# A change to a kernel

A Trainium2 kernel in raw Bass. Each change is traced through the code before it is run; then its result is given, and at the end why.

## The inputs

From the reference program:

~~~python
D_MODEL = 1024
BATCH = 1
SEQ = 256
DEPTH = 2
N_MIXERS = 2
N_RET_LAYERS = (DEPTH + 1) // 2
N_CONV_LAYERS = DEPTH // 2
RET_HEADS = D_MODEL // 256
RET_QK_DIM = D_MODEL // RET_HEADS
RET_V_DIM = 2 * D_MODEL // RET_HEADS
RET_CHUNK = 128
ROPE_BASE = 10000.0
CONV_WIDTH = 31
FF_DIM = 7 * D_MODEL // 2
N_EXPERTS = 8
TOP_K = 2
EPS = 1e-6
kernel_name = "hybrid_retention_conformer_moe"
_drawn_inputs = setup_inputs
def setup_inputs(seed: int = 0) -> dict:
    key = jax.random.key(seed)
    ks = jax.random.split(key, 20)
    f32 = jnp.float32
    D, F, E = D_MODEL, FF_DIM, N_EXPERTS
    ret_in = 2 * RET_HEADS * RET_QK_DIM + 2 * RET_HEADS * RET_V_DIM
    ret_v = RET_HEADS * RET_V_DIM
    def nrm(k, shape, fan_in):
        return jax.random.normal(k, shape, f32) * (fan_in ** -0.5)
    def gain(k, shape):
        return 1.0 + 0.02 * jax.random.normal(k, shape, f32)
    def bias(k, shape):
        return 0.02 * jax.random.normal(k, shape, f32)
    return {
        "x": jax.random.normal(ks[0], (BATCH, SEQ, D), f32),
        "positions": jnp.broadcast_to(jnp.arange(SEQ, dtype=jnp.int32)[None, :], (BATCH, SEQ)),
        "norm_mix_g": gain(ks[1], (DEPTH, D)),
        "norm_ffn_g": gain(ks[2], (DEPTH, D)),
        "final_norm_g": gain(ks[3], (D,)),
        "ret_w_in": nrm(ks[4], (N_RET_LAYERS, D, ret_in), D),
        "ret_w_out": nrm(ks[5], (N_RET_LAYERS, ret_v, D), ret_v),
        "conv_w_pw1": nrm(ks[6], (N_CONV_LAYERS, D, 2 * D), D),
        "conv_b_pw1": bias(ks[7], (N_CONV_LAYERS, 2 * D)),
        "conv_w_dw": nrm(ks[8], (N_CONV_LAYERS, CONV_WIDTH, D), CONV_WIDTH),
        "conv_b_dw": bias(ks[9], (N_CONV_LAYERS, D)),
        "conv_ln_g": gain(ks[10], (N_CONV_LAYERS, D)),
        "conv_ln_b": bias(ks[11], (N_CONV_LAYERS, D)),
        "conv_w_pw2": nrm(ks[12], (N_CONV_LAYERS, D, D), D),
        "conv_b_pw2": bias(ks[13], (N_CONV_LAYERS, D)),
        "ffn_w_gu": nrm(ks[14], (N_RET_LAYERS, D, 2 * F), D),
        "ffn_w_down": nrm(ks[15], (N_RET_LAYERS, F, D), F),
        "moe_w_router": nrm(ks[16], (N_CONV_LAYERS, D, E), D),
        "moe_w_gu": nrm(ks[17], (N_CONV_LAYERS, E, D, 2 * F), D),
        "moe_w_down": nrm(ks[18], (N_CONV_LAYERS, E, F, D), F),
    }
def setup_inputs(seed=0):
    import zlib
    import numpy as np
    out = dict(_drawn_inputs(seed))
    spreads = {}
    factors = {'final_norm_g': 9.07,
     'conv_b_pw1': 3.942,
     'conv_ln_g': 2.844,
     'conv_ln_b': 6.661,
     'conv_b_pw2': 4.827}
    for name, (base, spread) in spreads.items():
        noise = np.random.default_rng([zlib.crc32(name.encode()), seed]).standard_normal(out[name].shape)
        drawn = base * np.exp(spread * noise) if base else spread * noise
        out[name] = __import__('jax').numpy.asarray(drawn.astype(out[name].dtype))
    for name, factor in factors.items():
        out[name] = (out[name] * factor).astype(out[name].dtype)
    return out
~~~

## The kernel

This version passes the check below. Parts that the changes do not touch are left out, as marked.

~~~python
import numpy as np
import concourse.bass as bass
from concourse import mybir
from contextlib import ExitStack
SEQ, D, P = 256, 1024, 128
TILES = SEQ // P
HEADS, DQK, DV = 4, 256, 512
FF, NE = 3584, 8
TAPS = 31
EPS = 1e-6
BANK = 512
DC = D // P
RAW, SPLIT = 6, 3
BLK = 2048
# ... lines 15 to 19 left out
B_PW2 = B_PW1 + 8
# ... lines 21 to 26 left out
HALF = P // 2
VECTOR_CHUNKS = 4
GROUPS = 2 * (DC - VECTOR_CHUNKS)
EARLY_GROUPS = 5
SHIFTS = (TAPS + 1) // 2
QUARTER = D // 4
# ... lines 33 to 37 left out
def trunk(nc, x, positions, norm_mix_g, norm_ffn_g, final_norm_g, ret_w_in, ret_w_out, conv_w_pw1,
# ... lines 39 to 43 left out
    with ctx:
        ctx.enter_context(nc.allow_non_contiguous_dma(reason="small vectors"))
        cursor = [(nc.sbuf_base + 63) // 64 * 64]
        def at(name, shape, dt, where=None):
            size = int(np.prod(shape[1:])) * 4
            off = cursor[0] if where is None else where
            if where is None:
                cursor[0] += (size + 63) // 64 * 64
            assert off + size <= nc.sbuf_usable_end, (name, off + size)
            return nc.alloc_sbuf_tensor_at(name, shape, dt, offset=off)
        raw = [at(f"raw{i}", [P, BLK], f32) for i in range(RAW)]
        whi = [at(f"whi{i}", [P, BLK], f32r) for i in range(SPLIT)]
        wlo = [at(f"wlo{i}", [P, BLK], f32r) for i in range(SPLIT)]
        res = at("res", [P, TILES, D], f32)
        z_at = cursor[0]
        z = at("z", [P, TILES, D], f32)
# ... lines 60 to 63 left out
        gains = at("gains", [P, 2, D], f32)
        mats = at("mats", [P, 6, P], f32)
        ident, earlier, ones, iota, fold, share = (mats[:, i, :] for i in range(6))
# ... lines 67 to 69 left out
        wdwT = at("wdwT", [P, TAPS * DC], f32)
        ss = at("ss", [P, 2], f32)
        group_bias = at("group_bias", [P, GROUPS], f32, cursor[0] - 32)
# ... lines 73 to 75 left out
        lnv = at("lnv", [P, 2, 2], f32)
        mhalf = at("mhalf", [P, 8], f32)
        stage_at = cursor[0]
        o_at = stage_at
        gain_rows = at("gain_rows", [DC, P], f32, o_at)
        gain_cols = at("gain_cols", [P, DC], f32, o_at + 512)
        qk = at("qk", [P, 2, TILES, D], f32, o_at)
# ... lines 83 to 95 left out
        S = at("S", [P, 2, 384], f32, r_at + 8192)
# ... lines 97 to 103 left out
        hT = at("hT", [P, 4, TILES, 2 * P], f32r, stage_at)
        hTh, hTl, hTmix = hT[:, :, :, 0:P], hT[:, :, :, P:2 * P], hT[:, :, :, HALF:HALF + P]
        sgate = at("sgate", [P, TILES, BANK], f32, stage_at + 8192)
        hid = at("hid", [P, TILES, BANK], f32, stage_at + 12288)
# ... lines 108 to 112 left out
        conv_at = stage_at + 16384
        sig_tiles = [at("sig0", [P, 2, SEQ], f32, stage_at + 8192),
# ... lines 115 to 117 left out
        unread = at("unread", [P, TILES, D], f32, conv_at + 16384)
        unread3 = at("unread3", [P, TILES, D], f32, conv_at)
        uT = at("uT", [P, VECTOR_CHUNKS, PAD + SEQ], f32, stage_at + 10240)
        most_phases = at("most_phases", [P, GROUPS - 1, PHASE], f32, gains_at)
        last_phases = at("last_phases", [P, PHASE], f32, stage_at + 14816)
        phases = [most_phases[:, g, :] for g in range(GROUPS - 1)] + [last_phases[:, :]]
        group_taps = at("group_taps", [P, GROUPS, TAPS + 1], f32, conv_at + 46208)
        group_mats = [at(f"group_mats{g}", [P, SHIFTS * P], f32, where) for g, where in enumerate(
# ... lines 126 to 131 stand in the diff
        yh = at("yh", [P, 2, D], f32r, m_at)
        yl = at("yl", [P, 2, D], f32r, m_at + 8192)
        spare = [at("spare0", [P, BLK], f32, m_at), at("spare1", [P, BLK], f32, conv_at + 8192),
                 at("spare2", [P, BLK], f32, m_at + 8192), at("spare3", [P, BLK], f32, conv_at + 16384)]
        ring = raw + spare
        onehot = at("onehot", [P, TILES, 2 * P], f32r, m_at + 16384)
# ... lines 138 to 153 left out
        zeros = at("zeros", [P, BANK], f32r, m_at + 24000)
        z_rows = nc.dram_tensor("z_rows", (SEQ + 1, D), f32, kind="Internal").ap()
        table = nc.dram_tensor("slot_table", (2 * NE * P, 1), f32, kind="Internal").ap()
        by_slot = table.rearrange("(p n) o -> p (n o)", p=P)
        xg = at("xg", [P, 4, D], f32, conv_at)
# ... lines 159 to 163 left out
        both = at("both", [P, TILES], f32, m_at + 21760)
# ... lines 165 to 170 left out
        last_yh = at("last_yh", [P, D], f32r, conv_at + 8192)
        last_yl = at("last_yl", [P, D], f32r, conv_at + 12288)
        xb0 = at("xb0", [P, DC, 2 * P], f32r, conv_at + 16384)
        xb1 = at("xb1", [P, DC, 2 * P], f32r, z_at)
        acc = at("acc", [P, D], f32, m_at + 12288)
# ... lines 176 to 180 left out
        bank = [ctx.enter_context(nc.psum_tensor(f"bank{i}", [P, BANK], f32)) for i in range(8)]
        def sem(name):
            return ctx.enter_context(nc.semaphore(name))
        arrived = [sem(f"arrived{i}") for i in range(RAW)]
        spare_in = [sem(f"spare_in{i}") for i in range(len(spare))]
        hi_done = sem("hi_done")
        lo_done = sem("lo_done")
        pe_done = sem("pe_done")
# ... lines 189 to 231 left out
        u_done = sem("u_done")
# ... lines 233 to 235 left out
        tap_done = sem("tap_done")
        tap_seq = sem("tap_seq")
        y_pe = sem("y_pe")
        pad_set = sem("pad_set")
        y_done = sem("y_done")
        mu_ps = sem("mu_ps")
        yc_done = sem("yc_done")
        sq_done = sem("sq_done")
# ... lines 244 to 250 stand in the diff
        vl_done = sem("vl_done")
        identr_done = sem("identr_done")
        hT32_done = sem("hT32_done")
        hT32b_done = sem("hT32b_done")
        lg_ps = sem("lg_ps")
        lg_max = sem("lg_max")
# ... lines 257 to 260 left out
        moe_set = sem("moe_set")
# ... lines 262 to 321 left out
        idle = wlo[SPLIT - 1][:, 0:BANK]
# ... lines 323 to 335 left out
        def home(block, six=0):
            turn_of = block - B_MOE
            if not isinstance(six, int) or not 0 <= turn_of < MOE_BLOCKS:
                return block % RAW
            return FIRST_RING[turn_of % (len(ring) if turn_of < MOE_BLOCKS - RAW else MOE_BLOCKS - RAW)]
        def user_before(block):
            return max((b for b in range(block) if home(b) == home(block)), default=-1)
        def landings(block, six=0):
            place = home(block, six)
            split_in_two = sum(home(b) == place for b in range(B_PW1, min(B_PW2, block + 1)))
            if isinstance(six, int) and block < B_MOE + MOE_BLOCKS:
                return sum(home(b) == place for b in range(block + 1)) + split_in_two
            count = block // RAW + 1 + split_in_two
            if block >= B_MOE:
                first = range(B_MOE, B_MOE + MOE_BLOCKS)
                count += sum(home(b) == place for b in first) - sum(b % RAW == place for b in first)
# ... lines 352 to 357 left out
        def absolute(block, six):
            return (block + 6 * six, 0) if isinstance(six, int) else (block, six)
# ... lines 360 to 374 left out
        def _(sp):
# ... lines 376 to 378 left out
            def load(base, src, six=0):
# ... lines 380 to 382 left out
                if before >= 0:
                    sp.wait_ge(lo_done, before + 1 + 6 * six)
                elif place == RAW:
                    sp.wait_ge(lnb_ps, 1)
                elif place == RAW + 2:
                    sp.wait_ge(lo_done, B_MOE + 1)
# ... lines 389 to 425 left out
            for b in range(8):
                q, half = b // 2, b % 2
                sp.wait_ge(lo_done, B_PW1 + b - RAW + 1)
# ... lines 429 to 496 left out
        def _(pool):
            nc.gpsimd.memset(idle[:, :].bitcast(f32), 0.0).then_inc(idle_set, 1)
            nc.gpsimd.memset(ident, 0.0).then_inc(ident_set, 1)
# ... lines 500 to 520 left out
            nc.gpsimd.memset(zeros[:, :].bitcast(f32), 0.0).then_inc(moe_set, 1)
            nc.gpsimd.memset(onehotT[:, :, :].bitcast(f32), 0.0).then_inc(moe_set, 1)
            nc.gpsimd.memset(comb[:, :, 0:1], 0.0).then_inc(moe_set, 1)
# ... lines 524 to 527 left out
            nc.gpsimd.memset(plan[:, 0:2, 0:1], 0).then_inc(moe_set, 1)
            pool.wait_ge(var_sb, 1)
            nc.gpsimd.tensor_tensor(lnv[:, 1, :], lnv[:, 0, :], mhalf[:, 0:2], ALU.pow).then_inc(lnr_done, 1)
# ... lines 531 to 539 left out
            def own(ins):
                seq[0] += 1
                ins.then_inc(pool_seq, 1)
# ... lines 543 to 545 left out
            nc.gpsimd.dma_start(z_rows[SEQ:SEQ + 1, :].rearrange("o (a n) -> (o a) n", a=2),
                                zeros[0:2, :].bitcast(f32)).then_inc(table_set, 16)
# ... lines 548 to 616 left out
        def _(act):
            seq = [0]
            def own(ins):
                seq[0] += 1
                ins.then_inc(act_seq, 1)
# ... lines 622 to 643 left out
            def hi(base, six=0):
# ... lines 645 to 647 left out
                if base >= SPLIT:
                    act.wait_ge(whi_read, base - SPLIT + 1 + 6 * six)
                    act.wait_ge(lo_done, base - SPLIT + 1 + 6 * six)
                nc.scalar.activation(whi[base % SPLIT][:, :], ring[place][:, :], ACT.Copy).then_inc(hi_done, 1)
# ... lines 652 to 672 left out
            def vg(n):
# ... lines 674 to 678 left out
                for t in range(TILES):
                    dst = (v if n < 8 else sg)[:, n % 4, t, :]
                    last = nc.scalar.activation(dst, bank[2 * (n % 3) + t][:, :], ACT.Copy if n < 8 else ACT.Silu,
                                                scale=rstd[:, t:t + 1])
# ... lines 683 to 702 left out
            def gate(h):
                for t in range(TILES):
                    act.wait_ge(o_free, 2 * h + t + 1)
                    act.wait_ge(gr_rstd, h + 1)
                    nc.scalar.activation(o[:, h, t, :], o[:, h, t, :], ACT.Copy,
                                         scale=gr[:, 1, 2 * h + t:2 * h + t + 1]).then_inc(gated, 1)
# ... lines 709 to 736 left out
            def silu(s, before, tiles, scaled=False):
# ... lines 738 to 740 left out
                for t in range(tiles):
                    if scaled:
                        act.wait_ge(rstd_done, 4)
                        last = nc.scalar.activation(sgate[:, t, :], bank[t][:, :], ACT.Silu, scale=rstd[:, t:t + 1])
# ... lines 745 to 800 left out
            def group_mat(g, shares=(0, TAPS + 1)):
                for j in range(*shares):
                    last = nc.scalar.activation(group_mats[g][:, j * HALF:(j + 1) * HALF], fold[:, 0:HALF], ACT.Copy,
                                                scale=group_taps[:, g, j:j + 1])
                if shares[1] == TAPS + 1:
                    last.then_inc(late_mats, 1)
            def split_phases(c):
                act.wait_ge(u_done, c + 1)
                act.wait_ge(pad_set, GROUPS + 1)
                for h in range(2):
                    g = 2 * (c - VECTOR_CHUNKS) + h
                    for r in range(2):
                        last = nc.scalar.activation(phases[g][r * HALF:(r + 1) * HALF, PAD // 2:PHASE],
# ... lines 814 to 826 stand in the diff
            hi(B_PW1 + 3)
            hi(B_PW1 + 4)
            gate_sigmoid(0)
            act.wait_ge(early_mats, EARLY_GROUPS)
            group_mat(5, (0, 8))
            hi(B_PW1 + 5)
# ... lines 833 to 837 left out
            group_mat(5, (24, TAPS + 1))
            gate_sigmoid(2)
            hi(B_PW2)
# ... lines 841 to 849 left out
            hi(B_PW2 + 1)
            tap_out(5)
            hi(B_PW2 + 2)
            tap_out(6)
            tap_out(7)
            act.dma_start(gains[:, 0, :], final_norm_g.partition_broadcast(P)).then_inc(L["gain4"], 16)
            nc.scalar.activation(warm[:, 0:1], smallT[:, 0:1], ACT.Silu)
# ... lines 857 to 865 stand in the diff
                                         scale=smallT[:, DC + c:DC + c + 1]))
                nc.scalar.activation(xh[:, c, :, :], y[:, c, :].rearrange("p (t n) -> p t n", t=TILES), ACT.Copy).then_inc(vh_done, 1)
            hi(B_PW2 + 3)
            hi(B_MOE)
            hi(B_MOE + 1)
            def hT32_evac(t, q):
# ... lines 872 to 883 left out
            for t in range(TILES):
                act.wait_ge(z_done, 12 + 2 * t + 2)
                act.wait_ge(rstd_done, 6 + t + 1)
                nc.scalar.activation(z[:, t, :], z[:, t, :], ACT.Copy, scale=rstd[:, t:t + 1]).then_inc(zn_done, 1)
            nc.scalar.activation(identr[:, :], ident, ACT.Copy).then_inc(identr_done, 1)
# ... lines 889 to 1100 left out
            def part_full(e, part, tiles):
# ... lines 1102 to 1105 left out
                if part == PARTS - 1:
# ... lines 1107 to 1112 left out
            def solo_body(e, need):
                if isinstance(e, int):
                    for part in range(PARTS):
                        with act.If(need < 1):
                            part_few(e, part)
                        with act.Else():
                            with act.If(need > 1):
                                part_full(e, part, 2)
                            with act.Else():
                                part_full(e, part, 1)
# ... lines 1123 to 1195 left out
        def _(dve):
            seq = [0]
            def own(ins):
                seq[0] += 1
                ins.then_inc(dve_seq, 1)
                dve.wait_ge(dve_seq, seq[0])
            def lo(base, six=0):
                base, six = absolute(base, six)
                dve.wait_ge(hi_done, base + 1 + 6 * six)
                if base >= SPLIT:
# ... lines 1206 to 1211 stand in the diff
                    nc.vector.tensor_scalar(ms[:, t:t + 1], half_ms[:, t, 0:1], EPS, half_ms[:, t, 1:2], ALU.add,
                                            ALU.add).then_inc(ms_done, 1)
                    return
                nc.vector.tensor_scalar(ms[:, t:t + 1], ss[:, t:t + 1], 1.0 / D, EPS, ALU.mult, ALU.add).then_inc(ms_done, 1)
            def normalise(k, t, halves=(0, 1)):
                dve.wait_ge(L[f"gain{k}"], 16)
                dve.wait_ge(rstd_done, 2 * k + t + 1)
                for h in halves:
                    cols = slice(h * BANK, (h + 1) * BANK)
# ... lines 1221 to 1228 left out
            def xl_evac(k, tiles=range(TILES)):
                for t in tiles:
                    for q in range(2):
                        dve.wait_ge(xh_done, 4 * k + 2 * t + q + 1)
                        nc.vector.tensor_tensor(xl[:, 4 * q:4 * q + 4, t, :],
                                                bank[2 * t + q][:, :].rearrange("p (c n) -> p c n", c=4),
                                                xh[:, 4 * q:4 * q + 4, t, :].bitcast(f32),
                                                ALU.subtract).then_inc(xl_done, 1)
            def xl_first(t):
                for q in range(2):
                    dve.wait_ge(xh_done, 2 * t + q + 1)
                    nc.vector.tensor_tensor(xl[:, 4 * q:4 * q + 4, t, :],
                                            z[:, t, q * BANK:(q + 1) * BANK].rearrange("p (c n) -> p c n", c=4),
                                            xh[:, 4 * q:4 * q + 4, t, :].bitcast(f32), ALU.subtract).then_inc(xl_done, 1)
            def gain_first(t):
                for q in range(2):
                    dve.wait_ge(zT_done, 2 * t + q + 1)
                    nc.vector.tensor_tensor(z[:, t, q * BANK:(q + 1) * BANK].rearrange("p (c n) -> p c n", c=4),
                                            bank[2 * t + q][:, :].rearrange("p (c n) -> p c n", c=4),
                                            gain_cols[:, 4 * q:4 * q + 4].unsqueeze(2).to_broadcast([P, 4, P]),
# ... lines 1249 to 1281 left out
            def rope(n):
# ... lines 1283 to 1289 left out
                for t in range(TILES):
# ... lines 1291 to 1293 left out
                    cos = cs[:, 0, t, :].unsqueeze(1).to_broadcast([P, 4, P])
                    sin = cs[:, 1, t, :].unsqueeze(1).to_broadcast([P, 4, P])
# ... lines 1296 to 1300 left out
                    nc.vector.tensor_tensor(dst[:, :, 0, :], ah[:, :, 0, :], bh[:, :, 1, :], ALU.subtract)
# ... lines 1302 to 1322 left out
            def head(h):
# ... lines 1324 to 1332 left out
                for t in range(TILES):
                    m = 2 * h + t
                    nc.vector.scalar_tensor_tensor(o[:, h, t, :], bank[OB[h] + t][:, :], mv[:, m, 0:1], sg[:, h, t, :],
                                                   ALU.subtract, ALU.mult).then_inc(o_free, 1)
            def oTl_evac(h):
                for t in range(TILES):
                    dve.wait_ge(oTh_done, 2 * h + t + 1)
                    dst = oTl3 if h == HEADS - 1 else oTl[:, 4 * h:4 * h + 4, :]
                    nc.vector.tensor_tensor(dst[:, :, t * P:(t + 1) * P],
                                            bank[6 + t][:, :].rearrange("p (c n) -> p c n", c=4),
                                            oTh[:, 4 * h:4 * h + 4, t * P:(t + 1) * P].bitcast(f32),
                                            ALU.subtract).then_inc(oTl_done, 1)
# ... lines 1345 to 1429 left out
            def vl(c):
                dve.wait_ge(vh_done, c + 1)
                nc.vector.tensor_tensor(xl[:, c, :, :], y[:, c, :].rearrange("p (t n) -> p t n", t=TILES),
                                        xh[:, c, :, :].bitcast(f32), ALU.subtract).then_inc(vl_done, 1)
# ... lines 1434 to 1437 left out
            def group_tables():
                for h in range(2):
                    of = slice(h * HALF, (h + 1) * HALF)
                    for r in range(2):
                        lanes = slice(r * HALF, (r + 1) * HALF)
                        nc.vector.tensor_copy(
                            group_taps[lanes, h:GROUPS:2, 1 - r:TAPS + 1 - r],
                            wdwT[of, :].rearrange("p (k c) -> p c k", c=DC)[:, VECTOR_CHUNKS:DC, :])
                        nc.vector.tensor_copy(group_bias[lanes, h:GROUPS:2], smallT[of, VECTOR_CHUNKS:DC])
                nc.vector.memset(group_taps[0:HALF, :, 0:1], 0.0)
                own(nc.vector.memset(group_taps[HALF:P, :, TAPS:TAPS + 1], 0.0))
            def early_mat(g):
                nc.vector.tensor_tensor(group_mats[g][:, :].rearrange("p (j n) -> p j n", n=HALF),
                                        fold[:, 0:HALF].unsqueeze(1).to_broadcast([P, TAPS + 1, HALF]),
                                        group_taps[:, g, :].unsqueeze(2).to_broadcast([P, TAPS + 1, HALF]),
# ... lines 1453 to 1463 left out
            def hTl_chunks(half, signal):
                for t in range(TILES):
                    last = nc.vector.tensor_tensor(hT[:, 2 * half:2 * half + 2, t, P:2 * P],
                                                   bank[2 + t][:, half * SEQ:(half + 1) * SEQ].rearrange("p (c n) -> p c n", c=2),
                                                   hT[:, 2 * half:2 * half + 2, t, 0:P].bitcast(f32), ALU.subtract)
# ... lines 1469 to 1482 left out
            def glu(q):
                for m in range(2):
                    c = 2 * q + m
                    dve.wait_ge(sig_done, c + 1)
                    u = uT[:, c, PAD:PAD + SEQ] if c < VECTOR_CHUNKS else y[:, c, :]
                    nc.vector.scalar_tensor_tensor(u, bank[pw1_bank(q) + m][:, 0:SEQ],
                                                   smallT[:, 3 * DC + c:3 * DC + c + 1], sig(c),
                                                   ALU.add, ALU.mult).then_inc(u_done, 1)
            done = [0] * VECTOR_CHUNKS
            count = [0]
            def tap(c, k):
                if k:
                    dve.wait_ge(tap_seq, done[c])
                else:
                    dve.wait_ge(u_done, c + 1)
                w = wdwT[:, k * DC + c:k * DC + c + 1]
                if k == 0:
                    ins = nc.vector.tensor_scalar(y[:, c, :], uT[:, c, 0:SEQ], w, smallT[:, c:c + 1], ALU.mult, ALU.add)
                else:
                    ins = nc.vector.scalar_tensor_tensor(y[:, c, :], uT[:, c, k:k + SEQ], w, y[:, c, :], ALU.mult, ALU.add)
                ins.then_inc(tap_seq, 1)
# ... lines 1504 to 1529 left out
                tap(1, 20 + k)
                if k < 1:
                    tap(2, 13)
                else:
                    tap(3, 4 + k)
# ... lines 1535 to 1552 stand in the diff
                if c >= 2:
                    vl(c - 2)
                if c in (4, 6):
                    lo(B_PW2 + c // 2 - 1)
            for c in range(DC - 2, DC):
                vl(c)
            lo(B_PW2 + 3)
# ... lines 1560 to 1565 left out
            def add_halves(t):
                for h in range(2):
                    cols = slice(h * BANK, (h + 1) * BANK)
# ... lines 1569 to 1588 left out
            own(nc.vector.tensor_tensor(pairs[0], lg[:, :, :].unsqueeze(2).to_broadcast([P, TILES, NE, NE]),
                                        lg[:, :, :].unsqueeze(3).to_broadcast([P, TILES, NE, NE]), ALU.is_ge))
            own(nc.vector.tensor_tensor(w64[:, 1, :, :], w64[:, 0, :, :],
                                        route[:, 0:64].unsqueeze(1).to_broadcast([P, TILES, 64]), ALU.mult))
            own(nc.vector.tensor_tensor(pairs[0], pairs[1], pairs[1].rearrange("p t a b -> p t b a"), ALU.subtract))
            own(nc.vector.reduce_sum(rk[:, 1, :, :], pairs[0], AX.X))
            nc.vector.scalar_tensor_tensor(rk[:, 4, :, :], rk[:, 1, :, :], NE - 2.5,
                                           iota[:, 0:NE].unsqueeze(1).to_broadcast([P, TILES, NE]),
                                           ALU.add, ALU.is_lt).then_inc(sel_done, 1)
            for t in range(TILES):
                own(nc.vector.max(srt[:, t, :], lg[:, t, :]))
                dve.wait_ge(rstd_done, 6 + t + 1)
                last = nc.vector.tensor_scalar(rk[:, 7, t, :], lg[:, t, :], srt[:, t, 0:1], rstd[:, t:t + 1],
                                               ALU.subtract, ALU.mult)
# ... lines 1603 to 1623 left out
            dve.wait_ge(moe_set, 4)
# ... lines 1625 to 1631 left out
            own(nc.vector.tensor_tensor(planf[:, 4, 0:1], planf[:, 1, 0:1], planf[:, 2, 0:1], ALU.subtract))
# ... lines 1633 to 1635 left out
            def xl_gathered(e, banks=bank):
                for q in range(2):
                    dve.wait_ge(xeh_done, 2 * e + q + 1)
                    nc.vector.tensor_tensor(xl[:, 4 * q:4 * q + 4, 0, :], banks[q][:, :].rearrange("p (c n) -> p c n", c=4),
                                                   xh[:, 4 * q:4 * q + 4, 0, :].bitcast(f32), ALU.subtract).then_inc(xel_done, 1)
# ... lines 1641 to 1684 left out
            def y_lo(e):
                for n in range(2):
                    dve.wait_ge(yh_done, 2 * e + n + 1)
                    cols = slice(n * BANK, (n + 1) * BANK)
                    nc.vector.tensor_tensor(yl[:, 0, cols], DOWN[0][n][:, :], yh[:, 0, cols].bitcast(f32),
                                            ALU.subtract).then_inc(yl_done, 1)
# ... lines 1691 to 1737 left out
            def hidT_lo(s):
                dve.wait_ge(hTh_done, s)
                nc.vector.tensor_tensor(hT[:, :, 0, P:P + HALF], hidT, hT[:, :, 0, HALF:P].bitcast(f32),
                                        ALU.subtract).then_inc(hTl_done, 1)
# ... lines 1742 to 1860 left out
            def side_y_lo():
                for n in range(2):
                    dve.wait_ge(yh_done, 2 * SIDE + n + 1)
                    cols = slice(n * BANK, (n + 1) * BANK)
                    nc.vector.tensor_tensor(yl[:, 0, cols], SIDE_DOWN[0][n][:, :], yh[:, 0, cols].bitcast(f32),
                                            ALU.subtract).then_inc(yl_done, 1)
                dve.wait_ge(side_yh_done, 1)
                nc.vector.tensor_tensor(yl[:, 1, :], acc[:, :], yh[:, 1, :].bitcast(f32), ALU.subtract).then_inc(side_yl_done, 1)
# ... lines 1869 to 1999 left out
            for n in range(2):
                dve.wait_ge(yh_done, 2 * NE + n + 1)
                cols = slice(n * BANK, (n + 1) * BANK)
                nc.vector.tensor_tensor(last_yl[:, cols], DOWN[0][n][:, :], last_yh[:, cols].bitcast(f32),
                                        ALU.subtract).then_inc(yl_done, 1)
# ... lines 2005 to 2015 left out
        def _(pe):
# ... lines 2017 to 2031 left out
            def columns(base, acc, half, ready=None, tiles=TILES, six=0):
                pe.wait_ge(hi_done, base + 1 + 6 * six)
# ... lines 2034 to 2038 left out
                pe.wait_ge(lo_done, base + 1 + 6 * six)
# ... lines 2040 to 2057 left out
            def rows(base, ah, al, first_chunk, start, stop, six=0, banks=DOWN):
                pe.wait_ge(hi_done, base + 1 + 6 * six)
# ... lines 2060 to 2062 left out
                pe.wait_ge(lo_done, base + 1 + 6 * six)
# ... lines 2064 to 2066 left out
            def last_rows(base, ah, al, first_chunk, banks, between=None, ready=None, al_from=0):
                for t in range(TILES):
                    for r in range(2):
                        if t == 0:
                            if ready is not None:
                                ready(r)
                            pe.wait_ge(hi_done, base + r + 1)
# ... lines 2074 to 2076 left out
                        if t == 0:
                            pe.wait_ge(lo_done, base + r + 1)
# ... lines 2079 to 2087 left out
            def block_columns(base, dst, half, t, kind, six, final=False):
# ... lines 2089 to 2091 left out
                pe.wait_ge(lo_done, base + 1 + 6 * six)
                return columns_lo(base, dst, half, t, kind)
            def expert_gates(base, half, need, six):
                pe.wait_ge(hi_done, base + 1 + 6 * six)
# ... lines 2096 to 2101 left out
            def expert_ups(base, half, need, six):
                pe.wait_ge(hi_done, base + 1 + 6 * six)
# ... lines 2104 to 2131 left out
            def block_rows(base, first_chunk, stop, t, kind, six, down=DOWN, start=False, hid_T=hT, final=False):
# ... lines 2133 to 2135 left out
                pe.wait_ge(lo_done, base + 1 + 6 * six)
                return rows_lo(base, first_chunk, stop, t, kind, down, hid_T)
            def expert_rows(base, first_chunk, stop, need, six):
                pe.wait_ge(hi_done, base + 1 + 6 * six)
# ... lines 2140 to 2173 left out
            nc.tensor.transpose(bank[4][:, 0:DC], gain_rows[:, :], ident[0:DC, 0:DC]).then_inc(gain_ps, 1)
# ... lines 2175 to 2178 left out
            for n in range(3):
# ... lines 2180 to 2183 left out
                if n == 0:
# ... lines 2185 to 2189 left out
                    nc.tensor.transpose(bank[4][:, 256:304], small[:, :], ident[0:48, 0:48]).then_inc(small_ps, 1)
# ... lines 2191 to 2320 left out
            for t in range(TILES):
                for half in range(2):
                    base = B_FFN + half
                    if t == 0:
                        pe.wait_ge(hi_done, base + 1)
# ... lines 2326 to 2329 left out
                    if t == 0:
                        pe.wait_ge(lo_done, base + 1)
# ... lines 2332 to 2364 left out
            def channels(q, half):
                base = B_PW1 + 2 * q + half
                acc = [bank[pw1_bank(q) + m][:, 0:SEQ].rearrange("p (t n) -> p t n", t=TILES) for m in range(4)]
                pe.wait_ge(hi_done, base + 1)
                if q == 0:
                    pe.wait_ge(xh_done, 11 + half)
                for m in range(4):
                    for c in range(4):
                        kc, wh = 4 * half + c, whi[base % SPLIT][:, c * BANK + m * P:c * BANK + (m + 1) * P]
# ... lines 2374 to 2376 left out
                for m in range(4):
                    for c in range(4):
                        kc, wh = 4 * half + c, whi[base % SPLIT][:, c * BANK + m * P:c * BANK + (m + 1) * P]
                        last = nc.tensor.matmul(acc[m], wh, xl[:, kc, :, :], start=False, stop=False)
                last.then_inc(whi_read, 1)
                pe.wait_ge(lo_done, base + 1)
                for m in range(4):
                    for c in range(4):
                        kc, wl = 4 * half + c, wlo[base % SPLIT][:, c * BANK + m * P:c * BANK + (m + 1) * P]
                        last = nc.tensor.matmul(acc[m], wl, xh[:, kc, :, :], start=False, stop=kc == DC - 1)
                last.then_inc(pe_done, 1)
            for q in range(4):
                if q >= 2:
# ... lines 2390 to 2395 stand in the diff
                c, h = VECTOR_CHUNKS + g // 2, g % 2
                pe.wait_ge(phases_done, g // 2 + 1)
                if g < EARLY_GROUPS:
# ... lines 2399 to 2426 stand in the diff
                for c in range(2):
                    kc = 2 * r + c
                    for part, ready in ((xh, vh_done), (xl, vl_done)):
                        pe.wait_ge(ready, kc + 1)
                        for t in range(TILES):
                            for n in range(2):
                                last = nc.tensor.matmul(DOWN[t][n][:, :], part[:, kc, t, :],
                                                        whi[base % SPLIT][:, c * D + n * BANK:c * D + (n + 1) * BANK],
                                                        start=kc == 0 and ready is vh_done, stop=False)
                last.then_inc(whi_read, 1)
                pe.wait_ge(lo_done, base + 1)
                for t in range(TILES):
                    for c in range(2):
                        for n in range(2):
                            last = nc.tensor.matmul(DOWN[t][n][:, :], xh[:, 2 * r + c, t, :],
                                                    wlo[base % SPLIT][:, c * D + n * BANK:c * D + (n + 1) * BANK],
# ... lines 2443 to 2446 left out
            for t in range(TILES):
                for c in range(DC):
                    if c % 4 == 0:
                        pe.wait_ge(res_half, 2 * t + c // 4 + 1)
                    last = nc.tensor.transpose(bank[2 * t + c // 4][:, c % 4 * P:(c % 4 + 1) * P],
                                               res[:, t, c * P:(c + 1) * P], ident)
# ... lines 2453 to 2462 left out
                        else:
                            pe.wait_ge(hT32_done, 3)
                    last = nc.tensor.matmul(bank[4 + t][0:NE, 0:P], wr[:, c, :], hT32[:, c, t * P:(t + 1) * P],
                                            start=c == 0, stop=c == DC - 1)
                last.then_inc(lgT_ps, 1)
            for t in range(TILES):
# ... lines 2469 to 2477 stand in the diff
            nc.tensor.matmul(bank[5][:, 0:2 * NE], earlier, rk[:, 4, :, :].rearrange("p t e -> p (t e)"),
                             start=True, stop=False)
            nc.tensor.matmul(bank[5][:, NE:2 * NE], ones, rk[:, 4, 0, :], start=False, stop=True).then_inc(rank_ps, 1)
            for t in range(TILES):
                last = nc.tensor.matmul(bank[6][:, 0:NE], ones, rk[:, 4, t, :], start=t == 0, stop=t == TILES - 1)
            last.then_inc(rank_ps, 1)
            keep_busy(3)
# ... lines 2485 to 2494 left out
            def turn_rows(buffer, banks, halfway=None):
                for c in range(DC):
                    last = nc.tensor.transpose(banks[c // 4][:, c % 4 * P:(c % 4 + 1) * P], xg[:, buffer, c * P:(c + 1) * P],
                                               ident)
# ... lines 2499 to 2501 left out
            def side_gather():
                pe.wait_ge(side_rows_in, 32)
                for c in range(DC):
                    for t in range(TILES):
                        at_ = c % 2 * SEQ + t * P
                        last = nc.tensor.transpose(SCAT_SIDE[c // 2][:, at_:at_ + P], xg[:, 2 + t, c * P:(c + 1) * P], ident)
# ... lines 2508 to 2514 left out
            def scatter(e, tiles, banks=SCAT, back=onehotT, halves=(0, 1)):
                for n in halves:
                    cols = slice(n * BANK, (n + 1) * BANK)
# ... lines 2518 to 2535 left out
            def opening_gates(e, need):
                six = STEPS * e
                for half in range(2):
                    base = B_MOE + half
                    pe.wait_ge(xel_done, 2 * e + half + 1)
                    pe.wait_ge(hi_done, base + 1 + 6 * six)
# ... lines 2542 to 2548 left out
            def expert(e, need):
# ... lines 2550 to 2572 left out
                for n in range(2):
                    nc.tensor.matmul(DOWN[0][n][:, :], zeros[:, 0:P], zeros[:, :], start=True, stop=False)
# ... lines 2575 to 2603 left out
            pe.wait_ge(moe_set, 4)
# ... lines 2605 to 2617 left out
            def main_columns(base, dst, half, need, six):
                pe.wait_ge(hi_done, base + 1 + 6 * six)
# ... lines 2620 to 2635 left out
            def main_rows(base, first_chunk, stop, need, six):
                pe.wait_ge(hi_done, base + 1 + 6 * six)
# ... lines 2638 to 2660 left out
            def side_columns(base, half, need, six):
                pe.wait_ge(hi_done, base + 1 + 6 * six)
# ... lines 2663 to 2667 left out
            def side_fold(need, n):
                pe.wait_ge(gate1_out, n)
                with pe.If(need > 2):
                    nc.tensor.matmul(SIDE_BANKS[1][:, :], ident, side_hid[:, 1, :], start=True, stop=True).then_inc(gate1_ps, 1)
# ... lines 2672 to 2680 left out
            def side_rows(base, r, need, six):
                pe.wait_ge(hi_done, base + 1 + 6 * six)
# ... lines 2683 to 2832 left out
~~~

## The check

Each version is built for the chip and then run in the instruction-level simulator with its race detector on. The run must end, and the outputs must be finite and agree with the reference within bounds. A version can fail by a data race, a semaphore race, a deadlock, NaN or inf, wrong values, a read of memory that it has not written, or a refusal by the build. The simulator fills memory that was never written with NaN and refuses most reads of bytes that still belong to an earlier tile.

## Change 1, to the kernel above

~~~diff
--- before.py
+++ after.py
@@ -126,6 +126,7 @@
             [conv_at + 32768, conv_at, conv_at + 8192, conv_at + 16384, conv_at + 24576, stage_at, xt_at, xt_at + 8192])]
         bias2 = at("bias2", [P, D], f32, conv_at + 16384 + 9152 + 8192)
         warm = lnv[:, 0, :]
+        early_sum = at("early_sum", [P, 2, SEQ], f32, stage_at + 8192)
         diag = at("diag", [P, 8, P], f32, stage_at + 8192)
         hT32 = at("hT32", [P, DC, SEQ], f32, conv_at + 16384)
         m_at = conv_at + 24576
@@ -244,7 +245,7 @@
         var_ps = sem("var_ps")
         var_sb = sem("var_sb")
         lnr_done = sem("lnr_done")
-        lnd_done = sem("lnd_done")
+        sum_done = sem("sum_done")
         lnb_ps = sem("lnb_ps")
         yn_done = sem("yn_done")
         vh_done = sem("vh_done")
@@ -814,13 +815,14 @@
                                                     y[h * HALF:(h + 1) * HALF, c, r:SEQ:2], ACT.Copy)
                 last.then_inc(phases_done, 1)
             def tap_out(c):
-                act.wait_ge(tap_done, 2 * (c - VECTOR_CHUNKS) + 2)
                 for h in range(2):
                     g = 2 * (c - VECTOR_CHUNKS) + h
+                    act.wait_ge(tap_done, 2 * (c - VECTOR_CHUNKS) + 2 if c < DC - 1 else g + 1)
+                    taps_of = bank[2] if g == GROUPS - 1 else bank[c]
                     for part in range(2):
                         lanes = slice(part * HALF, (part + 1) * HALF)
                         last = nc.scalar.activation(y[h * HALF:(h + 1) * HALF, c, 1 - part:SEQ:2],
-                                                    bank[c][lanes, h * P:(h + 1) * P], ACT.Identity,
+                                                    taps_of[lanes, h * P:(h + 1) * P], ACT.Identity,
                                                     bias=group_bias[lanes, g:g + 1])
                 last.then_inc(y_pe, 1)
             hi(B_PW1 + 2)
@@ -857,9 +859,6 @@
             for c in range(DC):
                 act.wait_ge(yc_done, c + 1)
                 nc.scalar.activation(sq[:, c, :], y[:, c, :], ACT.Square).then_inc(sq_done, 1)
-            for t in range(TILES):
-                act.wait_ge(lnr_done, 1)
-                nc.scalar.activation(diag[:, t, :], ident, ACT.Copy, scale=lnv[:, 1, t:t + 1]).then_inc(lnd_done, 1)
             for c in range(DC):
                 act.wait_ge(yn_done, c + 1)
                 own(nc.scalar.activation(y[:, c, :], y[:, c, :], ACT.Silu, bias=smallT[:, 2 * DC + c:2 * DC + c + 1],
@@ -1206,6 +1205,15 @@
                     dve.wait_ge(pe_done, base - SPLIT + 1 + 6 * six)
                 nc.vector.tensor_tensor(wlo[base % SPLIT][:, :], ring[home(base, six)][:, :],
                                         whi[base % SPLIT][:, :].bitcast(f32), ALU.subtract).then_inc(lo_done, 1)
+            def lo_half(base, part):
+                cols = slice(part * D, (part + 1) * D)
+                if part == 0:
+                    dve.wait_ge(hi_done, base + 1)
+                    dve.wait_ge(pe_done, base - SPLIT + 1)
+                ins = nc.vector.tensor_tensor(wlo[base % SPLIT][:, cols], ring[home(*absolute(base, 0))][:, cols],
+                                              whi[base % SPLIT][:, cols].bitcast(f32), ALU.subtract)
+                if part == 1:
+                    ins.then_inc(lo_done, 1)
             def mean_square(k, t):
                 dve.wait_ge(ss_done, 2 * k + t + 1)
                 if k in (2, 4):
@@ -1535,18 +1543,30 @@
             for k in range(16):
                 tap(2, 14 + k)
                 tap(3, 15 + k)
+                if k == 8:
+                    nc.vector.tensor_tensor(early_sum[:, 0, :], y[:, 0, :], y[:, 1, :], ALU.add).then_inc(sum_done, 1)
+                if k == 12:
+                    dve.wait_ge(y_pe, 1)
+                    dve.wait_ge(sum_done, 1)
+                    nc.vector.tensor_tensor(early_sum[:, 0, :], early_sum[:, 0, :], y[:, VECTOR_CHUNKS, :],
+                                            ALU.add).then_inc(sum_done, 1)
             tap(2, 30)
-            lo(B_PW2)
+            dve.wait_ge(tap_seq, TAPS * VECTOR_CHUNKS)
+            nc.vector.tensor_tensor(early_sum[:, 1, :], y[:, 2, :], y[:, 3, :], ALU.add).then_inc(sum_done, 1)
+            dve.wait_ge(sum_done, 3)
+            nc.vector.tensor_tensor(early_sum[:, 0, :], early_sum[:, 0, :], early_sum[:, 1, :], ALU.add).then_inc(sum_done, 1)
             dve.wait_ge(L["wr"], 16)
             nc.vector.tensor_tensor(wr[:, :, :], wr[:, :, :], smallT[:, 5 * DC:6 * DC].unsqueeze(2).to_broadcast([P, DC, NE]),
                                     ALU.mult).then_inc(wr_done, 1)
             dve.wait_ge(mu_ps, 1)
             for c in range(DC):
                 nc.vector.tensor_tensor(y[:, c, :], y[:, c, :], bank[0][:, 0:SEQ], ALU.subtract).then_inc(yc_done, 1)
+            lo_half(B_PW2, 0)
             dve.wait_ge(var_ps, 1)
             own(nc.vector.scalar_tensor_tensor(diag[:, 0:TILES, :], bank[1][:, 0:SEQ].rearrange("p (t n) -> p t n", t=TILES),
                                                EPS, ident.unsqueeze(1).to_broadcast([P, TILES, P]), ALU.add, ALU.mult))
             nc.vector.reduce_sum(lnv[:, 0, :], diag[:, 0:TILES, :], AX.X).then_inc(var_sb, 1)
+            lo_half(B_PW2, 1)
             dve.wait_ge(lnb_ps, 1)
             for c in range(DC):
                 nc.vector.tensor_tensor(y[:, c, :], y[:, c, :], bank[3][:, 0:SEQ], ALU.mult).then_inc(yn_done, 1)
@@ -2390,6 +2410,9 @@
                     pe.wait_ge(u_done, 2 * q - 2)
                 for half in range(2):
                     channels(q, half)
+            def keep_busy(products):
+                for _ in range(products):
+                    nc.tensor.matmul(bank[7][:, :], zeros[:, 0:P], zeros[:, :], start=True, stop=True)
             def mean_sum(c, first, last):
                 return nc.tensor.matmul(bank[0][:, 0:SEQ], share, y[:, c, :], start=first, stop=last)
             for g in range(GROUPS):
@@ -2399,28 +2422,32 @@
                     pe.wait_ge(early_mats, g + 1)
                 else:
                     pe.wait_ge(late_mats, g - EARLY_GROUPS + 1)
+                if g == GROUPS - 1:
+                    pe.wait_ge(u_done, 8)
+                taps_of = bank[2] if g == GROUPS - 1 else bank[c]
                 for m in range(SHIFTS):
-                    last = nc.tensor.matmul(bank[c][:, h * P:(h + 1) * P], group_mats[g][:, m * P:(m + 1) * P],
+                    last = nc.tensor.matmul(taps_of[:, h * P:(h + 1) * P], group_mats[g][:, m * P:(m + 1) * P],
                                             phases[g][:, m:m + P], start=m == 0, stop=m == SHIFTS - 1)
                 last.then_inc(tap_done, 1)
             pe.wait_ge(u_done, 8)
-            pe.wait_ge(tap_seq, 91)
-            mean_sum(0, True, False)
-            mean_sum(1, False, False)
-            for n in range(DC - VECTOR_CHUNKS):
+            for n in range(1, DC - VECTOR_CHUNKS):
                 pe.wait_ge(y_pe, n + 1)
-                mean_sum(VECTOR_CHUNKS + n, False, False)
-            pe.wait_ge(tap_seq, TAPS * VECTOR_CHUNKS)
-            mean_sum(2, False, False)
-            mean_sum(3, False, True).then_inc(mu_ps, 1)
+                mean_sum(VECTOR_CHUNKS + n, n == 1, False)
+            pe.wait_ge(sum_done, 4)
+            nc.tensor.matmul(bank[0][:, 0:SEQ], share, early_sum[:, 0, :], start=False, stop=True).then_inc(mu_ps, 1)
+            pe.wait_ge(moe_set, 1)
+            keep_busy(3)
             for c in range(DC):
                 pe.wait_ge(sq_done, c + 1)
                 last = nc.tensor.matmul(bank[1][:, 0:SEQ], share, sq[:, c, :], start=c == 0, stop=c == DC - 1)
             last.then_inc(var_ps, 1)
+            keep_busy(8)
+            pe.wait_ge(lnr_done, 1)
             for t in range(TILES):
-                pe.wait_ge(lnd_done, t + 1)
-                last = nc.tensor.matmul(bank[3][:, t * P:(t + 1) * P], ones, diag[:, t, :], start=True, stop=True)
+                last = nc.tensor.matmul(bank[3][:, t * P:(t + 1) * P], lnv[:, 1, t:t + 1].to_broadcast([P, P]), ident,
+                                        start=True, stop=True)
             last.then_inc(lnb_ps, 1)
+            keep_busy(6)
             for r in range(4):
                 base = B_PW2 + r
                 pe.wait_ge(hi_done, base + 1)
@@ -2469,9 +2496,6 @@
                 pe.wait_ge(lgT_done, t + 1)
                 last = nc.tensor.transpose(bank[6][:, t * NE:(t + 1) * NE], lgT[:, t * P:(t + 1) * P], ident[0:NE, 0:NE])
             last.then_inc(lg_ps, 1)
-            def keep_busy(products):
-                for _ in range(products):
-                    nc.tensor.matmul(bank[7][:, :], zeros[:, 0:P], zeros[:, :], start=True, stop=True)
             pe.wait_ge(moe_set, 4)
             keep_busy(6)
             pe.wait_ge(sel_done, 1)
~~~

### Trace

1. The diff, in order:
   - It adds `early_sum` `[P, 2, SEQ]` at `stage_at + 8192`.
   - `lnd_done` is replaced by `sum_done`.
   - `tap_out(7)` waits per group and reads group 7 from `bank[2]`.
   - ACT no longer builds `diag` for the inverse deviation.
   - DVE gains `lo_half` on `wlo[B_PW2 % 3]`.
   - DVE forms partial sums of y chunks 0 to 4, inside and after the last tap loop.
   - `lo(B_PW2)` moves behind the mean subtraction and is split.
   - PE moves `keep_busy` (`bank[7]`, `zeros`) earlier, puts group 7 in `bank[2]`, and shortens the mean in `bank[0]`.
   - PE fills `bank[3]` from a broadcast `lnv` column and `ident`.

2. Space of `early_sum`. It is 2 x 256 x 4 = 2048 bytes, `stage_at + 8192` to `+10240`. `uT` starts at exactly `+10240`. `group_mats[5]` is 16 x 128 x 4 = 8192 bytes at `stage_at`, ending at `+8192`. The span equals that of `sig0`. Could a sigmoid still be needed at k = 8? `glu(q)` waits `sig_done` and reads on DVE. The last loop prints no `glu`, nor does the code after it, and PE needs `u_done` 8, so all `glu` calls stand earlier on the same queue. ACT's sigmoid writes are ordered by `sig_done`.

3. `diag` covers `+8192` to `+12288`, over `early_sum`. DVE writes it after `var_ps`. PE reads `early_sum` in the product that increments `mu_ps`, and DVE has waited for `mu_ps`. That write-after-read is ordered.

4. Are y0 and y1 final at k = 8? The total is 31 x 4 = 124 taps. The last loop holds 32 and `tap(2, 30)` one, so 124 - 33 = 91 precede it, matching the old `tap_seq, 91`. At k = 8 the loop has issued 18 taps, up to 109. `tap(3, 23)` waits for `tap(3, 22)`, tap 107, and the count rises in the strict FIFO order the Trainium skill gives for VectorE. Taps 1 to 91 are complete.

5. The other sums. At k = 12, `y_pe` 1 orders ACT's y4 and `sum_done` 1 orders the in-place operand. After the loop, `tap_seq` 124 covers y2 and y3; the third add writes slot 1 and raises `sum_done` to 3. The fourth waits for 3, so slots 0 and 1 have both landed, and raises it to 4. PE waits for 4. Only DVE increments this semaphore, in order. The value is y0 + y1 + y4 + y2 + y3, each once.

6. Can the new `y_pe` wait close a cycle? `tap_out(4)` needs groups 0 and 1, which need `phases_done` 1 and `early_mats` 2. Before it ACT may pass `hi(B_PW2)`, needing `lo_done` of B_PW1 + 6. All eight PW1 low parts are needed before `u_done` can reach 8, hence before the last loop. Lines 841 to 849 are left out, but no printed wait points beyond k = 12.

7. Group 7 in `bank[2]`. `channels(q)` for q = 3 reuses the banks of q = 1, and q = 2 those of q = 0. Groups of chunk 4 write `bank[4]` after `u_done` 5, which fits banks 4 to 7 for q = 2 and 0 to 3 for q = 3. Might `bank[2]` still hold a gate being read? The new `pe.wait_ge(u_done, 8)` follows every `glu`, and each `glu` follows its `sig_done`. With either bank assignment, 8 covers all readers.

8. `tap_out(7)`: h = 0 waits 7 and reads `bank[7]` columns 0:128 while PE fills `bank[2]`, a different bank. h = 1 waits 8 and reads `bank[2]` columns 128:256, exactly what g = 7 wrote. For c below 7 the wait is still the pair's count, so no read meets a write of the other half. The later gain DMA over `most_phases` follows the count 8.

9. Mean: n = 1, 2, 3 give chunks 5, 6, 7, with start at n = 1 and stop on the `early_sum` product. `bank[0]` is free by `u_done` 8. The accumulation covers all eight chunks.

10. `keep_busy(3)` writes `bank[7]`. Its last reader is `tap_out(7)` at h = 0; PE has waited `y_pe` 4, raised by the last activation of that call. For `zeros`, the printed increments of `moe_set` are zeros, onehotT, comb and plan, giving 4, the count waited for later; thus 1 is the memset of `zeros`. Its bytes, `conv_at + 48576` to `50624`, lie past `group_taps`, which ends at 47232. Pool's earlier waits in lines 500 to 520 are left out. Pool waits for `var_sb` only after these memsets, so nothing printed makes the memset depend on the variance.

11. `bank[3]`. The stationary operand holds `lnv[k, 1, t]` in every column and the moving one is `ident`, so out[m, n] = lnv[n, 1, t]. This equals the old `ones` times `diag`. Both are fp32 in SBUF, and the broadcast is a step of 0 on a free dimension, with partitions from dim 0. Pool writes the column and increments `lnr_done`, which PE now waits for itself. ACT's removed wait for `lnr_done` remains implied through `lnb_ps` and `yn_done`. The `warm` activation ahead of ACT's squares touches `lnv[:, 0]` only, and thus before `var_ps`.

12. `lo_half`. The slices are 0:1024 and 1024:2048 of 2048 columns. `absolute(B_PW2, 0)` returns `(B_PW2, 0)`, and `home` gives `B_PW2 % 6`, as before. Part 0 waits for `hi_done` and `pe_done`; part 1 alone increments, after part 0 in order. `lo(B_PW2 + 1)` still comes later, so the counts keep their meaning.

13. Does the delay of that increment deadlock? PE's first wait for it is after `lnb_ps`; ACT's `hi(B_PW2 + 3)` is after the `yn_done` loop. DVE issues part 1 before waiting for `lnb_ps`. One path remains: DVE now waits for `L["wr"]` before it. The queue order of the `wr` load lies in omitted lines. PW2 loads and the first two six-slot reuses need only PW1 low parts, so no printed line ties `wr` to this block.

14. `keep_busy(8)` and `(6)` touch only `bank[7]`, with no other engine reading it then. If `DOWN` includes that bank, its first product has start=True on the same engine and discards the zeros.

15. The riskiest new access is group 7's write to `bank[2]`, closed by `pe.wait_ge(u_done, 8)`. The remaining doubt is the unprinted queue order around `wr` and the Pool memsets. The forecast is that the run ends with matching values.

Verdict before the run: it passes the check (chance of passing: 86 in 100).

### Result

The version passed the check. It also gave the right result on a Trainium2 chip.

## Why change 1 passed

A near version failed with a data race:

~~~text
PsumBankConflict: PSUM bank conflict (core 0): Activation READ(bank4) and the earlier PE WRITE(bank4) both use PSUM bank 4, partitions 0-31, and nothing orders them: the earlier instruction is PE instruction #2401 and engine Activation is only synchronized with PE instructions through #2385.
Prior Instruction I-9500 :  PE Matmult out=[dt.float32@bank4_set+128:[[512, 128], [1, 128]]] in=[dt.float32@most_phases_109_set+158:[[1001, 128], [1, 128]], dt.float32@group_mats1_113_set+1920:[[2048, 128], [1, 128]]] start_tensor_calc=False stop_tensor_calc=True tile_size=(128, 128) tile_position=(0, 0)  update:S[tap_done]++1
[cut]
~~~

From that version to this one:

~~~diff
--- before.py
+++ after.py
@@ -818,9 +818,10 @@
                 for h in range(2):
                     g = 2 * (c - VECTOR_CHUNKS) + h
-                    act.wait_ge(tap_done, g + 1)
+                    act.wait_ge(tap_done, 2 * (c - VECTOR_CHUNKS) + 2 if c < DC - 1 else g + 1)
+                    taps_of = bank[2] if g == GROUPS - 1 else bank[c]
                     for part in range(2):
                         lanes = slice(part * HALF, (part + 1) * HALF)
                         last = nc.scalar.activation(y[h * HALF:(h + 1) * HALF, c, 1 - part:SEQ:2],
-                                                    bank[c][lanes, h * P:(h + 1) * P], ACT.Identity,
+                                                    taps_of[lanes, h * P:(h + 1) * P], ACT.Identity,
                                                     bias=group_bias[lanes, g:g + 1])
                 last.then_inc(y_pe, 1)
@@ -2422,6 +2423,9 @@
                 else:
                     pe.wait_ge(late_mats, g - EARLY_GROUPS + 1)
+                if g == GROUPS - 1:
+                    pe.wait_ge(u_done, 8)
+                taps_of = bank[2] if g == GROUPS - 1 else bank[c]
                 for m in range(SHIFTS):
-                    last = nc.tensor.matmul(bank[c][:, h * P:(h + 1) * P], group_mats[g][:, m * P:(m + 1) * P],
+                    last = nc.tensor.matmul(taps_of[:, h * P:(h + 1) * P], group_mats[g][:, m * P:(m + 1) * P],
                                             phases[g][:, m:m + P], start=m == 0, stop=m == SHIFTS - 1)
                 last.then_inc(tap_done, 1)
~~~

The easiest break is overlapping `tap_out` with the next group's products. The rule, from the message and the Trainium skill's PSUM page, is that two engines need an order per bank and 32-partition quadrant; different columns do not help.

The near version waited `act.wait_ge(tap_done, g + 1)` and kept both groups of a chunk in `bank[c]`. ACT, freed by group 0, read bank4 with nothing ordering that read after PE's write to bank4 at +128. The named write is the last product of group 1: `group_mats1` at +1920 is 15 x 128, and it increments `tap_done`. ACT was ordered only through #2385, 16 instructions before #2401, which is one group of `SHIFTS` = 16.

Now chunks 4 to 6 wait `2 * (c - VECTOR_CHUNKS) + 2`, so both halves are written before either is read. Chunk 7 keeps the early read, but `taps_of = bank[2] if g == GROUPS - 1 else bank[c]` sends group 7 elsewhere, on both PE and ACT. PE's `pe.wait_ge(u_done, 8)` precedes that write. It follows all eight `glu` reads, and each `glu` waits for `sig_done`, so no gate is still read from `bank[2]`. The later `keep_busy` writes to `bank[7]` follow `y_pe` 4. Dropping the `u_done` wait was not run.

The trace in hindsight. The forecast was right. Step 8 decided the near version's fault: the pair's count for c below 7, and different banks for c = 7. Step 7 closed the new risk in `bank[2]`, with `pw1_bank` left out but both assignments covered.



Step 6 rested on left-out lines for the place of `tap_out(4)`, step 10 for Pool's earlier waits, and step 13 for the queue order of the `wr` load. The simulator pass shows that none of these deadlocks there, and the separate chip run gave the right result.

To carry over. When a PSUM reader's wait is split so that it starts after half of a bank is written, check whether the producer's next write goes to the same bank and quadrant, whatever the columns. If that write is moved to another bank, check that its wait covers the last reader of the new bank.
